# A change to a kernel

A Trainium2 kernel in Tile. Each change is traced through the code before it is run; then its result is given, and at the end why.

## The inputs

From the reference program:

~~~python
D_MODEL = 1024
BATCH = 1
SEQ = 512
DEPTH = 2
N_MIXERS = 4
D_FF = 2816
EPS = 1e-6
S5_GROUP = 16
S5_GROUPS = D_MODEL // S5_GROUP
S5_STATE = 64
DT_MIN = 1e-3
DT_MAX = 1e-1
CONV_W = 31
GM_CHUNK = 128
GM_E = 2 * D_MODEL
GM_HEADS = 8
HEAD_DIM = 64
AT_HEADS = D_MODEL // HEAD_DIM
PATTERNS = ((128, 1), (512, 4), (2048, 16))
N_PATTERNS = len(PATTERNS)
BLOCK = 128
NUM_BUCKETS = 32
MAX_DISTANCE = 2048
kernel_name = "hybrid_interleaved_s5_conv_gmlp_dilated_attn"
~~~

The reference program's inputs, by name, type and shape:

~~~text
x: float32 [1, 512, 1024]
norm_pre: float32 [2, 3, 1024]
norm_post: float32 [2, 3, 1024]
ffn_w1: float32 [2, 2, 1024, 2816]
ffn_w3: float32 [2, 2, 1024, 2816]
ffn_w2: float32 [2, 2, 2816, 1024]
rel_bias: float32 [32, 48]
s5_w_in: float32 [1, 1024, 1024]
s5_a_re: float32 [1, 64, 64]
s5_a_im: float32 [1, 64, 64]
s5_log_dt: float32 [1, 64]
s5_b_re: float32 [1, 64, 64, 16]
s5_b_im: float32 [1, 64, 64, 16]
s5_c_re: float32 [1, 64, 16, 64]
s5_c_im: float32 [1, 64, 16, 64]
s5_d: float32 [1, 1024]
s5_w_glu: float32 [1, 1024, 1024]
s5_b_glu: float32 [1, 1024]
s5_w_out: float32 [1, 1024, 1024]
cv_w_in: float32 [1, 1024, 2048]
cv_b_in: float32 [1, 2048]
cv_dw: float32 [1, 31, 1024]
cv_dw_b: float32 [1, 1024]
cv_ln_g: float32 [1, 1024]
cv_ln_b: float32 [1, 1024]
cv_w_out: float32 [1, 1024, 1024]
cv_b_out: float32 [1, 1024]
gm_w_in: float32 [0, 1024, 4096]
gm_b_in: float32 [0, 4096]
gm_ln_g: float32 [0, 2048]
gm_ln_b: float32 [0, 2048]
gm_w_s: float32 [0, 8, 128, 128]
gm_b_s: float32 [0, 8, 128]
gm_w_out: float32 [0, 2048, 1024]
gm_b_out: float32 [0, 1024]
at_w_qkv: float32 [0, 1024, 9216]
at_w_out: float32 [0, 1024, 1024]
~~~

## The kernel

This version passes the check below. Parts that the changes do not touch are left out, as marked.

~~~python
from contextlib import ExitStack
import concourse.bass as bass
import concourse.tile as tile
from concourse import mybir
from concourse._compat import with_exitstack
F32 = mybir.dt.float32
F32R = mybir.dt.float32r
AF = mybir.ActivationFunctionType
ALU = mybir.AluOpType
P = 128
T = 512
NK = 8
NF = 22
EPS_SUM = 1024e-6
V_PRE, V_POST, V_BGLU, V_CBIN, V_DWB, V_LNG, V_LNB, V_CBOUT, V_DW = 0, 48, 96, 104, 120, 128, 136, 144, 152
CONV_W = 31
ND = 9
C_TAPS = (31, 31, None, None, None, None, None, 23)
NL = 2
S5_ORDER = "ktwpdocgl"
S5_WANT = (8, 9, 10, 11, 11, 11, 11, 11, 11)
BUD_D = (3, 8, 18, 18, 18, 18)
FFN_AHEAD = 4
PREP_UP, PREP_DOWN = 2.8, 2.7
PREP_FIRST = (4.5, 2.0, 0.0, 1.0)
S5_FIRST = 2
@with_exitstack
def trunk(ctx: ExitStack, tc: tile.TileContext, h, plan):
    nc = tc.nc
    PE, ACT, DVE, POOL = nc.tensor, nc.scalar, nc.vector, nc.gpsimd
    ctx.enter_context(tc.manual_schedule())
    cpool = ctx.enter_context(tc.tile_pool(name="cpool", bufs=1))
    pages = ctx.enter_context(tc.tile_pool(name="pages", bufs=39))
    rawp = ctx.enter_context(tc.tile_pool(name="rawp", bufs=3))
    statp = ctx.enter_context(tc.tile_pool(name="statp", bufs=2))
    tmpp = ctx.enter_context(tc.tile_pool(name="tmpp", bufs=5))
    psp = ctx.enter_context(tc.tile_pool(name="psp", bufs=8, space=bass.MemoryType.PSUM))
    count = [0]
    def nm(s):
        count[0] += 1
        return f"{s}{count[0]}"
    def page(dt=F32R):
        return pages.tile([P, 2, T], dt, tag="pg", name=nm("pg"))
    def flat(v):
        return v.rearrange("p a b -> p (a b)")
    def tmp():
        return tmpp.tile([P, T], F32, tag="tmp", name=nm("tmp"))
    def psum():
        return psp.tile([P, T], F32, tag="ps", name=nm("ps"))
    x = cpool.tile([P, NK, T], F32, name="x")
    vec = cpool.tile([P, h["vec"].shape[1]], F32, name="vec")
    gsc = cpool.tile([P, 96], F32, name="gsc")
    ones = cpool.tile([P, P], F32, name="ones")
    eps = cpool.tile([P, 1], F32, name="eps")
    lng = cpool.tile([P, 8], F32, name="lng")
    units = [h[name][i] for name, i in plan["units"]]
    NU = len(units)
    raws, halves = {}, {}
    ptr = {"dma": 0, "split": 0}
    lo_engine = [DVE]
    late = []
    def w_dma(n):
        while ptr["dma"] <= min(n, NU - 1):
            r = rawp.tile([P, 1024], F32, tag="raw", name=nm("raw"))
            nc.sync.dma_start(out=r, in_=units[ptr["dma"]])
            raws[ptr["dma"]] = r
            ptr["dma"] += 1
    def want(n):
        while ptr["split"] <= min(n, NU - 1):
            u = ptr["split"]
            w_dma(u)
            r = raws.pop(u)
            hi, lo = page(), page()
            hv, lv = hi.rearrange("p a b -> p (a b)"), lo.rearrange("p a b -> p (a b)")
            ACT.copy(hv, r)
            if lo_engine[0] is None:
                late.append((lv, r, hv))
            else:
                lo_engine[0].tensor_tensor(lv, r, hv.bitcast(F32), op=ALU.subtract)
            halves[u] = tuple(v.rearrange("p (k m) -> p k m", m=P) for v in (hv, lv))
            ptr["split"] += 1
            w_dma(u + 3)
    def want_late():
        while late:
            lv, r, hv = late.pop(0)
            DVE.tensor_tensor(lv, r, hv.bitcast(F32), op=ALU.subtract)
    def mm3(out, u, s, xh, xl, start, stop):
        hi, lo = halves[u]
        PE.matmul(out, lhsT=hi[:, s, :], rhs=xh, start=start, stop=False)
        PE.matmul(out, lhsT=hi[:, s, :], rhs=xl, start=False, stop=False)
        PE.matmul(out, lhsT=lo[:, s, :], rhs=xh, start=False, stop=stop)
    def stat(acc):
        ps = psum()
        PE.matmul(ps[:, : acc.shape[1]], lhsT=ones, rhs=acc, start=True, stop=True)
        return ps[:, : acc.shape[1]]
    def rsqrt_steps(ps, y, add=True):
        n = y.shape[1]
        y0, u = tmp()[:, :n], tmp()[:, :n]
        ACT.activation(y0, ps, AF.Abs_reciprocal_sqrt, bias=eps if add else 0.0)
        return [
            lambda: DVE.scalar_tensor_tensor(u, y0, -0.5, y0, op0=ALU.mult, op1=ALU.mult),
            lambda: DVE.scalar_tensor_tensor(u, ps, EPS_SUM if add else 0.0, u, op0=ALU.add, op1=ALU.mult),
            lambda: DVE.scalar_tensor_tensor(y, u, 1.5, y0, op0=ALU.add, op1=ALU.mult),
        ]
    def rsqrt(ps, y):
        for f in rsqrt_steps(ps, y):
            f()
    def stat_tile():
        return statp.tile([P, T], F32, tag="acc", name=nm("acc"))
    def y_tile():
        return statp.tile([P, T], F32, tag="y", name=nm("y"))
    bg = {q: [] for q in "DPKT"}
    cost, credit = [0.0], [0.0]
    def tick(q, budget):
        for stage in "TK":
            now, bg[stage] = bg[stage], []
            for g in now:
                if next(g, StopIteration) is not StopIteration:
                    bg[stage].append(g)
        credit[0] += budget
        while bg[q] and credit[0] > 0:
            before = cost[0]
            done = next(bg[q][0], StopIteration)
            if done is StopIteration:
                bg[q].pop(0)
            elif done == "wait":
                break
            credit[0] -= cost[0] - before
        if not bg[q]:
            credit[0] = 0.0
    def flush():
        while any(bg.values()):
            for q in "DP":
                tick(q, 100.0)
    FULL = slice(0, T)
    HALVES = (slice(0, T // 2), slice(T // 2, T))
    def split_hi(k, cs, xn, pre):
        ACT.activation(xn[k][:, 0, cs], x[:, k, cs], AF.Copy, scale=gsc[:, pre + k : pre + k + 1])
    def x_square(k, cs, acc2):
        sq = tmp() if k else acc2
        ACT.activation(sq[:, cs], x[:, k, cs], AF.Square)
        return sq
    def x_plus(sq, cs, acc2):
        if sq is not acc2:
            DVE.tensor_tensor(acc2[:, cs], acc2[:, cs], sq[:, cs], op=ALU.add)
    def split_lo(k, cs, xn, pre):
        g = gsc[:, pre + k : pre + k + 1]
        DVE.scalar_tensor_tensor(
            xn[k][:, 1, cs], x[:, k, cs], g, xn[k][:, 0, cs].bitcast(F32), op0=ALU.mult, op1=ALU.subtract
        )
    def entry_step(k, cs, xn, u0, ps4, outs=range(4)):
        for j in outs:
            mm3(ps4[j][:, cs], u0 + j, k, xn[k][:, 0, cs], xn[k][:, 1, cs], k == 0, k == NK - 1)
    def start(pre):
        xn = [page() for _ in range(NK)]
        acc2 = stat_tile()
        ps4 = [psum() for _ in range(4)]
        for i in range(11):
            PE.matmul(ps4[2][:, :P], lhsT=ones, rhs=ones, start=True, stop=True)
        pieces = []
        for u in range(2):
            hi, lo = (flat(page()) for _ in range(2))
            pieces.append((raws.pop(u), hi, lo))
            halves[u] = tuple(v.rearrange("p (k m) -> p k m", m=P) for v in (hi, lo))
        ptr["split"] = 2
        def split_part(u, n):
            r, hi, lo = (v[:, T * n : T * n + T] for v in pieces[u])
            ACT.copy(hi, r)
            DVE.tensor_tensor(lo, r, hi.bitcast(F32), op=ALU.subtract)
        def part_hi(k):
            ACT.activation(xn[k][:, 0, :], x[:, k, :], AF.Copy, scale=gsc[:, pre + k : pre + k + 1])
        def squares(k):
            if k == 0:
                ACT.activation(acc2, x[:, k, :], AF.Square)
            else:
                sq = tmp()
                ACT.activation(sq, x[:, k, :], AF.Square)
                POOL.tensor_tensor(acc2, acc2, sq, op=ALU.add)
        for k in range(NK):
            part_hi(k)
            split_lo(k, FULL, xn, pre)
            if k in (0, 4):
                split_part(0, k // 4)
                split_part(1, k // 4)
            entry_step(k, FULL, xn, 0, ps4, (0, 1))
            if k:
                squares(k - 1)
        want(2)
        squares(NK - 1)
        want(3)
        for j in (2, 3):
            for k in range(NK):
                entry_step(k, FULL, xn, 0, ps4, (j,))
        return {"xn": xn, "ps": ps4, "acc2": acc2, "u": 0}
    def entry_norm(e, carry=False):
        ps = stat(e["acc2"])
        e["y"] = y_tile()
        rsqrt(ps, e["y"])
        if carry:
            e["acc"] = stat_tile()
            DVE.tensor_scalar(e["acc"], ps, EPS_SUM, EPS_SUM / P, op0=ALU.add, op1=ALU.mult)
    def proj(u0, nk, rhs, post, nl, pre, xn, bias=None, lead=None, carried=None, defer=True):
        acc = stat_tile() if carried is None else carried
        acc2 = stat_tile()
        hp = [page(F32) for _ in range(4)]
        hs = [hp[m // 2][:, m % 2, :] for m in range(NK)]
        un = u0 + nk
        def unit(m, k):
            return u0 + (m * nk + k) // 8, (m * nk + k) % 8
        def product(m, k, ps, cs):
            u, s = unit(m, k)
            mm3(ps, u, s, rhs[k][:, 0, cs], rhs[k][:, 1, cs], k == 0, k == nk - 1)
        def evac(m, ps, cs):
            plus(square(m, ps, cs), cs)
        def square(m, ps, cs):
            sq = tmp() if m or carried is not None else acc
            ACT.activation(sq[:, cs], ps, AF.Square, bias=0.0 if bias is None else bias[:, m : m + 1])
            return sq
        def plus(sq, cs):
            if sq is not acc:
                DVE.tensor_tensor(acc[:, cs], acc[:, cs], sq[:, cs], op=ALU.add)
        def copy(m, ps, cs):
            if bias is None:
                DVE.tensor_copy(hs[m][:, cs], ps)
            else:
                DVE.tensor_scalar(hs[m][:, cs], ps, bias[:, m : m + 1], None, op0=ALU.add)
# ... lines 227 to 239 left out
        for m in range(0 if lead is None else 4, NK - nl):
            ps = psum()
            for k in range(nk):
                if k == 0 or unit(m, k)[1] == 0:
                    want(min(unit(m, k)[0] + 2, un - 1))
                product(m, k, ps, FULL)
                if k == 1 and pend:
                    evac(*pend)
                    copy(*pend)
# ... lines 249 to 259 left out
        A, B = HALVES
# ... lines 261 to 269 left out
        for i, (m, k) in enumerate((m, k) for m in last for k in range(nk)):
# ... lines 271 to 281 left out
            product(m, k, psb[m], B)
            if k == nk - 1 and m != NK - 1:
                evac(m, psb[m], B)
                copy(m, psb[m], B)
# ... lines 286 to 289 left out
        def scaled(cs, k):
            ts[cs.start, k] = t = tmp()
            DVE.tensor_tensor(t[:, cs], hs[k][:, cs], y[:, cs], op=ALU.mult)
        def added(cs, k):
            t = ts.pop((cs.start, k))
            DVE.scalar_tensor_tensor(
                x[:, k, cs], t[:, cs], gsc[:, post + k : post + k + 1], x[:, k, cs], op0=ALU.mult, op1=ALU.add
            )
            if pre is not None:
                split_hi(k, cs, xn, pre)
                if not defer:
                    sqs[cs.start, k] = x_square(k, cs, acc2)
            else:
                (nc.sync, nc.scalar)[k % 2].dma_start(out=h["out"][:, k, cs], in_=x[:, k, cs])
        side, sqs = [], {}
        at = (2, 5, 5, 6) if pre is None else (4, 4, 4, 5)
        for s in range(len(todo) + 2):
            if s < len(todo):
                if s == NK:
                    while side:
                        side.pop(0)()
                scaled(*todo[s])
            if side:
                side.pop(0)()
            if 1 <= s <= len(todo):
                added(*todo[s - 1])
            if pre is not None and s == at[0]:
                sq = square(NK - 1, pb, B)
            if s == at[1]:
                plus(sq, B)
                if pre is None:
                    copy(NK - 1, pb, B)
            if pre is not None and s == at[2]:
                sb = stat(acc[:, B])
            if pre is not None and s == at[3]:
                copy(NK - 1, pb, B)
            if s >= 2 and pre is not None:
                cs, k = todo[s - 2]
                split_lo(k, cs, xn, pre)
                if s == 2:
                    want_late()
                if not defer:
                    x_plus(sqs.pop((cs.start, k)), cs, acc2)
                entry_step(k, cs, xn, un, ps4)
            if pre is None and s == at[0]:
                sq = square(NK - 1, pb, B)
            if pre is None and s == at[2]:
                sb = stat(acc[:, B])
            if s == at[3]:
                side = rsqrt_steps(sb, y[:, B], carried is None)
        if pre is not None and defer:
            want(un + 4)
            for k in range(NK):
                x_plus(x_square(k, FULL, acc2), FULL, acc2)
        return {"xn": xn, "ps": ps4, "acc2": acc2, "u": un} if pre is not None else None
    def ffn(e, post, pre, defer=True):
        u0, xn = e["u"], e["xn"]
        g = []
        def evac(m, pa, pb):
            a = tmp()
            DVE.tensor_tensor(a, pa, e["y"], op=ALU.mult)
            ACT.activation(a, a, AF.Silu)
            DVE.tensor_tensor(a, pb, a, op=ALU.mult)
            t = page()
            ACT.copy(t[:, 0, :], a)
            DVE.tensor_tensor(t[:, 1, :], a, t[:, 0, :].bitcast(F32), op=ALU.subtract)
            g.append(t)
        pend = None
        want(u0 + 6)
        for m in range(2, NF):
            pa, pb = psum(), psum()
            for j, ps in enumerate((pa, pb)):
                want(u0 + 2 * m + j)
                for k in range(NK):
                    mm3(ps, u0 + 2 * m + j, k, xn[k][:, 0, :], xn[k][:, 1, :], k == 0, k == NK - 1)
                    if m == 2 and j == 0 and k == 4:
                        entry_norm(e, True)
                    if k == 3:
                        n = 2 * m - 4 + j
                        tick("D", PREP_FIRST[n] if n < len(PREP_FIRST) else PREP_UP)
            if FFN_AHEAD and m > 2:
                want(u0 + 2 * m + FFN_AHEAD)
            if m == 2:
# ... lines 373 to 381 left out
    if any(k == "s5" for k, _ in plan["subs"]):
        drp = ctx.enter_context(tc.tile_pool(name="drp", bufs=1, space=bass.MemoryType.DRAM))
        tab_d = drp.tile([8, P, 3584], F32, name="tab_d")
        f_d = drp.tile([256, P], F32, name="f_d")
        u_d = drp.tile([8, P, T], F32, name="u_d")
        y_d = drp.tile([8, P, T], F32, name="y_d")
        m4 = cpool.tile([P, 32], F32, name="m4")
    def s5_params(tb, F):
        scr = [page(F32).rearrange("p a (b n) -> p (a b) n", n=32) for _ in range(2)]
        ident = tmp()[:, :P]
        prm = tmp()[:, :96]
# ... lines 393 to 396 left out
        free = [s[:, j, :] for s in scr for j in range(32)]
        def new():
            return free.pop()
        def tt(a, b, op, o=None):
            cost[0] += 0.18
            o = new() if o is None else o
            DVE.tensor_tensor(o, a, b, op=op)
            return o
        def ts(a, c, op, c2=None, op2=None, o=None):
            cost[0] += 0.18
            o = new() if o is None else o
            if op2 is None:
                DVE.tensor_scalar(o, a, c, None, op0=op)
            else:
                DVE.tensor_scalar(o, a, c, c2, op0=op, op1=op2)
            return o
        def stt(a, c, b, op, op2, o=None):
            cost[0] += 0.18
            o = new() if o is None else o
            DVE.scalar_tensor_tensor(o, a, c, b, op0=op, op1=op2)
            return o
        M, A, S = ALU.mult, ALU.add, ALU.subtract
        MAGIC = 12582912.0
        def rnd(v):
            ts(v, MAGIC, A, o=v)
            return ts(v, MAGIC, S, o=v)
        def give(*vs):
            free.extend(vs)
        def exp(v, o):
            c = ts(v, -104.0, ALU.max, 89.0, ALU.min)
# ... lines 427 to 477 left out
        def cmul(a, b, o):
            t1, t2 = tt(a[0], b[0], M), tt(a[1], b[1], M)
            t3, t4 = tt(a[0], b[1], M), tt(a[1], b[0], M)
            tt(t1, t2, S, o=o[0])
            tt(t3, t4, A, o=o[1])
            give(t1, t2, t3, t4)
            return o
# ... lines 485 to 488 left out
        tt(dt, ai, M, o=v)
        cs, sn = new(), new()
# ... lines 491 to 506 left out
        tt(mag, cs, M, o=a1[0])
        tt(mag, sn, M, o=a1[1])
# ... lines 509 to 513 left out
        tt(mag, mag, M, o=mag)
        tt(mag, mag, M, o=m4)
# ... lines 516 to 518 left out
        tt(den, t2, A, o=den)
        DVE.reciprocal(den, den)
        f = (new(), new())
        tt(nr, ar, M, o=f[0])
# ... lines 523 to 525 left out
        tt(nr, ai, M, o=t2)
# ... lines 527 to 538 left out
        def turned():
            pst = [psum() for _ in range(2)]
            for a in range(2):
                PE.transpose(pst[a][:, :P], F[:, a * P : a * P + P], ident)
            bg["T"].append(store(pst))
            return
            yield
        def store(pst):
            ft = tmp()[:, :256].rearrange("p (a c) -> p a c", a=2)
            for a in range(2):
                DVE.tensor_copy(ft[:, a, :], pst[a][:, :P])
            nc.sync.dma_start(out=f_d.rearrange("(a r) c -> r a c", a=2), in_=ft)
            yield
        bg["K"].append(turned())
    def s5_turn(tb):
        def double(src, w, er, ei, n):
            re, im = src[:, 0, :, :n], src[:, 1, :, :n]
            cost[0] += 6 * max(0.15, 0.09 + er.shape[1] * n * 0.00105)
            for o, a, b in zip(w, (re, im, re, im), (er, ei, ei, er)):
                DVE.tensor_tensor(o[:, :, :n], a, b, op=ALU.mult)
            for d, op in enumerate((ALU.subtract, ALU.add)):
                DVE.tensor_tensor(src[:, d, :, n : 2 * n], w[2 * d][:, :, :n], w[2 * d + 1][:, :, :n], op=op)
        H, wp = page(F32).rearrange("p r (q c) -> p r q c", c=16), flat(page(F32))
        w = [wp[:, 256 * a : 256 * a + 256].rearrange("p (q c) -> p q c", c=8) for a in range(4)]
        DVE.memset(H[:, 0, :, 0:1], 1.0)
# ... lines 564 to 570 left out
        def begin(i):
            E = page(F32).rearrange("p r (q c) -> p r q c", q=4)
            ACT.copy(E[:, :, :, 0:16], H[:, :, 4 * i : 4 * i + 4, :])
            return E
        nxt = begin(0)
        for i in range(8):
            E = nxt
            s = slice(4 * i, 4 * i + 4)
            for j in range(4, 7):
                n = 1 << j
                er, ei = (v[:, j, s].unsqueeze(2).to_broadcast([P, 4, n]) for v in (tb["er"], tb["ei"]))
                double(E, w, er, ei, n)
                if j == 5 and i < 7:
                    nxt = begin(i + 1)
                yield
            nc.sync.dma_start(out=tab_d[i, :, 2048:3072], in_=flat(E.rearrange("p r q c -> p r (q c)")))
    def s5_in():
        M, A, S = ALU.mult, ALU.add, ALU.subtract
        def load(i):
            bt, fb = page(F32), page(F32)
            nc.sync.dma_start(out=flat(bt), in_=h["s5b"][i, :, :1024])
            for t in range(4):
                src = f_d[t * 64 + i * 8 : t * 64 + i * 8 + 8, :].rearrange("r c -> (r c)")
                nc.sync.dma_start(out=flat(fb)[32 * t : 32 * t + 32, :], in_=src.partition_broadcast(32))
            return bt, fb
        nxt = load(0)
        yield
        for i in range(8):
            bt, fb = nxt
            if i < 7:
                nxt = load(i + 1)
            t = page(F32)
            DVE.tensor_tensor(t[:, 0, :], fb[:, 1, :], bt[:, 1, :], op=M)
            DVE.tensor_tensor(t[:, 1, :], fb[:, 1, :], bt[:, 0, :], op=M)
# ... lines 605 to 613 left out
    def s5_ops(tb, F, tiles):
        M, A, S = ALU.mult, ALU.add, ALU.subtract
        Fv = F.rearrange("p (t i r q) -> p t i r q", t=4, i=8, r=2)
        quads = lambda z: z.rearrange("p (q k g) -> p q k g", q=4, k=4)
        qms, bx, mms, cbs = [page(F32) for _ in range(2)], page(F32), page(F32), page(F32)
        q4s = [v.rearrange("p (r q g) -> p r q g", r=2, q=4) for v in tb["q4"]]
        wk = flat(page(F32))
        for v in qms + [bx, mms]:
            POOL.memset(flat(v), 0.0)
# ... lines 623 to 628 left out
        def load(i):
            v, d = cbs[:, 0, 256 * (i % 2) :][:, :256], cbs[:, 1, 128 * (i % 4) :][:, :128]
            nc.sync.dma_start(out=v, in_=h["s5b"][i, :, 1024:1280])
            nc.sync.dma_start(out=d, in_=h["s5b"][i, :, 1280:])
            return v.rearrange("p (n q f) -> p n q f", n=4, q=4), d.rearrange("p (q g) -> p q g", q=4)
        busy = []
        def kernels(i, d, qm):
            ps = psum()
            busy.clear()
            for q in range(4):
                for r in range(2):
                    PE.matmul(
                        ps[:, q * P : q * P + P],
                        lhsT=bx[:, r, q * P : q * P + P],
# ... lines 643 to 645 left out
                    )
            bg["T"].append(toeplitz(i, d, ps))
            return
            yield
        def toeplitz(i, d, ps):
            mm = mms[:, i % 2, :]
            mv, pv = quads(mm), quads(ps)
            DVE.tensor_tensor(pv[:, :, 0, :], pv[:, :, 0, :], d, op=A)
            cost[0] += 0.3
            yield
            for t in range(4):
                s = slice(32 * t, 32 * t + 32)
                ACT.copy(mv[s, :, t:4, :], pv[s, :, 0 : 4 - t, :])
            nc.sync.dma_start(out=tab_d[i, :, 3072:3584], in_=mm)
            yield
        nxt = load(tiles[0])
        yield
        for i in tiles:
# ... lines 664 to 698 left out
            yield
            while busy:
                yield "wait"
            busy.append(i)
            for s, f in groups:
                ACT.copy(
                    bx[s].rearrange("p r (q k g) -> p (r q) k g", q=4, k=4)[:, :, :, f],
                    bb[s].rearrange(rq).unsqueeze(2).to_broadcast([64, 8, 4, 16]),
                )
            bg["K"].append(kernels(i, d, qm))
            yield
    def s5_prep():
        def params():
            p0, p1 = (flat(page(F32)) for _ in range(2))
            F, tb = p0[:, 640:896], {}
            for j, n in enumerate(("ar", "ai", "nar", "nai")):
# ... lines 715 to 719 left out
            yield from s5_params(tb, F)
            bg["D"].append(s5_turn(tb))
            bg["D"].append(s5_ops(tb, F, range(S5_FIRST)))
            bg["P"].append(s5_ops(tb, F, range(S5_FIRST, 8)))
            bg["P"].append(s5_in())
        bg["D"].append(params())
        next(bg["D"][0])
    def s5(e, post, pre):
        u0, xn = e["u"], e["xn"]
        M, A, D = ALU.mult, ALU.add, ALU.subtract
# ... lines 730 to 732 left out
        def load(i, parts):
            if not 0 <= i <= 7:
                return
            for a in parts:
                v = page(F32)
                w = 512 if a == 3 else 1024
                nc.sync.dma_start(out=flat(v)[:, :w], in_=tab_d[i, :, 1024 * a : 1024 * a + w])
                tabs.setdefault(i, {})[a] = v.rearrange("p r (q s) -> p r q s", q=4)
        def stacked(d):
            return d.rearrange("(t f) (q c) -> (f q) t c", t=4, q=4)
        def stack(i):
            if i <= 7:
                u = tmp()
                DVE.tensor_tensor(u, banks.pop(i), e["y"], op=M)
                nc.sync.dma_start(out=stacked(u_d[i]), in_=quad(u))
        def unstack(i):
            if i <= 7:
                nc.sync.dma_start(out=tabs[i][3][:, 1].rearrange("p q c -> p (q c)"), in_=u_d[i])
        def inputs(i):
            p, mu = tabs[i][0], tabs[i][3]
            wk[i] = [quad(psum()) for _ in range(2)]
            for r, b in enumerate(wk[i]):
                for j in range(4):
                    PE.matmul(b[:, j, :], lhsT=p[:, r, j, :], rhs=mu[:, 1, j, :], start=True, stop=True)
        def decay(i):
            if i <= 7:
                cf[i] = stat_tile()
                ACT.copy(quad(cf[i])[:, :, 1:], m4[:, 4 * i : 4 * i + 4].unsqueeze(2).to_broadcast([P, 4, n]))
                POOL.memset(quad(cf[i])[:, :, 0:1], 0.0)
        def turn(i):
            b0, b1 = wk[i]
            c, s = tabs[i][2][:, 0], tabs[i][2][:, 1]
            X, Y = (page(F32).rearrange("p r (q c) -> p r q c", q=4) for _ in range(2))
            DVE.tensor_tensor(X[:, 0], b0, c, op=M)
            DVE.tensor_tensor(Y[:, 0], b1, s, op=M)
            POOL.tensor_tensor(X[:, 0], X[:, 0], Y[:, 0], op=A)
            DVE.tensor_tensor(X[:, 1], b1, c, op=M)
            DVE.tensor_tensor(Y[:, 1], b0, s, op=M)
            DVE.tensor_tensor(X[:, 1], X[:, 1], Y[:, 1], op=D)
            wk[i] = X, Y
        def scan(i):
            X, Y = wk[i]
            f = cf.pop(i)
            for r in range(2):
                DVE.tensor_tensor_scan(
                    Y[:, r].rearrange("p q c -> p (q c)"), f, X[:, r].rearrange("p q c -> p (q c)"), 0.0, op0=M, op1=A
                )
        def back(i):
            X, Y = wk.pop(i)
            c, s = (tabs[i][2][:, r, :, :n] for r in range(2))
            S = page(F32).rearrange("p r (q c) -> p r q c", q=4)
            st[i] = S, X
            for v in (S, X):
                POOL.memset(v[:, :, :, 0:1], 0.0)
            POOL.tensor_tensor(S[:, 0, :, 1:], Y[:, 0, :, :n], c, op=M)
            DVE.scalar_tensor_tensor(X[:, 0, :, 1:], Y[:, 1, :, :n], -1.0, s, op0=M, op1=M)
            DVE.tensor_tensor(S[:, 1, :, 1:], Y[:, 0, :, :n], s, op=M)
            DVE.tensor_tensor(X[:, 1, :, 1:], Y[:, 1, :, :n], c, op=M)
        def outputs(i):
            q, mu = tabs[i][1], tabs[i][3]
            del tabs[i]
            S = st.pop(i)
            ps = psum()
            for j in range(4):
                o = ps[:, j * P : j * P + P]
                PE.matmul(o, lhsT=mu[:, 0, j, :], rhs=mu[:, 1, j, :], start=True, stop=False)
                for r in range(2):
                    for v in S:
                        PE.matmul(o, lhsT=q[:, r, j, :], rhs=v[:, r, j, :], start=False, stop=r == 1 and v is S[1])
            return ps
        def gelu(i, ps):
            ys[i] = tmp()
            ACT.activation(ys[i], ps, AF.Gelu_apprx_tanh)
        def y_out(i):
            if i >= 0:
                nc.sync.dma_start(out=y_d[i], in_=ys.pop(i))
        def y_in(i):
            if i >= 0:
                if i % 2 == 0:
                    yf[i], yf[i + 1] = (lambda v: (v[:, 0, :], v[:, 1, :]))(page(F32))
                nc.sync.dma_start(out=quad(yf[i]), in_=stacked(y_d[i]))
        def parts(i):
            if i >= 0:
                t = yhl[i] = page()
                ACT.copy(t[:, 0, :], yf[i])
                DVE.tensor_tensor(t[:, 1, :], yf[i], t[:, 0, :].bitcast(F32), op=D)
        banks = {j: e["ps"][j] for j in range(4)}
        cf = {}
        def win(j, norm=False):
            want(u0 + j)
            banks[j] = psum()
            for k in range(NK):
                mm3(banks[j], u0 + j, k, xn[k][:, 0, :], xn[k][:, 1, :], k == 0, k == NK - 1)
                if norm and k == 0:
                    entry_norm(e)
        g0 = u0 + 8
        def glu_step(j0, bank, k):
            if k >= 0:
                for j in range(4):
                    glu_part(j0, bank, j, k)
        def glu_part(j0, bank, j, k):
            mm3(bank[j], g0 + j0 + j, k, yhl[k][:, 0, :], yhl[k][:, 1, :], k == 0, k == NK - 1)
# ... lines 835 to 841 left out
        stack(1)
        unstack(0)
        unstack(1)
        win(5)
        stack(2)
# ... lines 847 to 850 left out
        for s in range(9):
# ... lines 852 to 855 left out
            if s == 3:
                g4.extend(psum() for _ in range(4))
            if s:
                back(s - 1)
            y_out(s - 2)
            load(s + 2, (0,))
            unstack(s + 2)
            load(s + 2, (2,))
            load(s + 1, (1,))
# ... lines 865 to 867 left out
            for c in S5_ORDER:
                if c == "t" and s <= 7:
                    turn(s)
                if c == "p":
# ... lines 872 to 876 left out
                if c == "d":
                    decay(s + 1)
                if c == "c" and s <= 7:
                    scan(s)
                if c == "g":
                    glu_step(0, g4, s - 3)
                if c == "o" and s:
                    po = outputs(s - 1)
                if c == "l" and s:
                    gelu(s - 1, po)
        z = []
        def gates(bank, j0):
            sg = {}
            for j in range(j0, j0 + 5):
                if j < j0 + 4:
                    sg[j] = tmp()
                    ACT.activation(sg[j], bank[j - j0], AF.Sigmoid, bias=vec[:, V_BGLU + j : V_BGLU + j + 1])
                    DVE.tensor_tensor(sg[j], sg[j], yf[j], op=M)
                if j > j0:
                    v, t = sg.pop(j - 1), page()
                    ACT.copy(t[:, 0, :], v)
                    DVE.tensor_tensor(t[:, 1, :], v, t[:, 0, :].bitcast(F32), op=D)
                    z.append(t)
        y_out(7)
        parts(6)
        want(g0 + 5)
        y_in(7)
        want(g0 + 7)
        h4.extend(psum() for _ in range(4))
        glu_step(0, g4, 6)
        for j in range(4):
            for k in range(4 if j == 3 else 5):
                glu_part(4, h4, j, k)
        parts(7)
        glu_step(0, g4, 7)
        ACT.preload_act_table(AF.Sigmoid)
        gates(g4, 0)
        for j in range(4):
            for k in range(4 if j == 3 else 5, NK):
                glu_part(4, h4, j, k)
        want(g0 + 11)
        gates(h4, 4)
        return proj(
            u0 + 16, NK, z, post, NL, pre, [page() for _ in range(NK)], lead=lambda s: (FULL, s) if s < NK else None
        )
    if any(k == "conv" for k, _ in plan["subs"]):
        drc = ctx.enter_context(tc.tile_pool(name="drc", bufs=1, space=bass.MemoryType.DRAM))
        z_d = drc.tile([8, P, T], F32, name="z_d")
        c_d = drc.tile([8, P, T], F32, name="c_d")
    def conv(e, post, pre):
        u0, xn = e["u"], e["xn"]
        M, A, S = ALU.mult, ALU.add, ALU.subtract
        nat = lambda v: v.rearrange("p (c t) -> p t c", t=4)
        per = lambda v: v.rearrange("p (t c) -> p t c", t=4)
        quad = lambda v: v.rearrange("p (q c) -> p q c", q=4)
        cp = [page(F32) for _ in range(4)]
        cs = [cp[i // 2][:, i % 2, :] for i in range(NK)]
        nk = stat_tile()
        zs, ops = {}, {}
        queue = []
        fin = []
        def dw(i, w):
            return vec[:, V_DW + 31 * i + w : V_DW + 31 * i + w + 1]
        def gate(i, pa, pb):
            y = e["y"]
            a, b = tmp(), tmp()
            DVE.tensor_tensor(b, pb, y, op=M)
            ACT.activation(b, b, AF.Sigmoid, bias=vec[:, V_CBIN + 8 + i : V_CBIN + 9 + i])
            DVE.tensor_tensor(a, pa, y, op=M)
            bi = vec[:, V_CBIN + i : V_CBIN + i + 1]
            if C_TAPS[i] is None:
                DVE.scalar_tensor_tensor(a, a, bi, b, op0=A, op1=M)
                nc.sync.dma_start(out=z_d[i], in_=a)
                z = pages.tile([P, 4, P + 8], F32, tag="pg", name=nm("pg"))
                DVE.memset(z[:, :, 0:8], 0.0)
                src = z_d[i].rearrange("(q f) (t c) -> t f q c", q=4, t=4)
                for t in range(4):
                    nc.sync.dma_start(out=z[32 * t : 32 * t + 32, :, 8:], in_=src[t])
                zs[i] = z
                return
            z = flat(page(F32))
            DVE.memset(z[:, 0:32], 0.0)
            DVE.scalar_tensor_tensor(nat(z[:, 32:544]), per(a), bi, per(b), op0=A, op1=M)
            fp = flat(page(F32))
            f = [fp[:, :T], fp[:, T:]]
            queue.append(taps_dve(i, z, C_TAPS[i], f))
            if C_TAPS[i] < CONV_W:
                diagonals(z, C_TAPS[i])
                parts.extend(f)
        def taps_dve(i, z, n, acc):
            for w in range(n):
                v = z[:, 2 + w : 2 + w + T]
                a = acc[w % 2]
                if w == 0 and i == NK - 1:
                    DVE.scalar_tensor_tensor(nat(a), nat(v), dw(i, w), per(nk), op0=M, op1=A)
                elif w == 0:
# ... lines 973 to 978 left out
            if n == CONV_W:
                DVE.tensor_tensor(per(cs[i]), nat(acc[0]), nat(acc[1]), op=A)
                fin.append(lambda: shifted(i))
            yield
        def diagonals(z, n):
            ps = psum()
            for w in range(n, CONV_W):
                PE.matmul(
                    ps,
                    lhsT=dg[:, (w - n) * P : (w - n + 1) * P],
                    rhs=z[:, 2 + w : 2 + w + T],
                    start=w == n,
                    stop=w == CONV_W - 1,
                )
            parts.append(ps)
        parts = []
        def shifted(i):
            if i == 0:
                ps = psum()
                PE.matmul(ps, lhsT=ones, rhs=cs[0], start=True, stop=True)
                fin.append(lambda: shift(ps))
            fin.append(lambda: sums_of(i))
        def shift(ps):
            ACT.activation(nk, ps, AF.Copy, scale=-1.0 / P)
            have.append(0)
        have = []
        seen = []
        def sums_of(i):
            if not have:
                fin.append(lambda: sums_of(i))
                return
            if C_TAPS[i] is None:
                DVE.scalar_tensor_tensor(cs[i], cs[i], vec[:, V_DWB + i : V_DWB + i + 1], nk, op0=A, op1=A)
            else:
                DVE.tensor_tensor(cs[i], cs[i], nk, op=A)
            sq = tmp()
            ACT.activation(sq, cs[i], AF.Square)
            seen.append((cs[i], sq))
        def sum_up(c, sq, halves, last=False):
            for n in halves:
                for j, v in enumerate((c, sq)):
                    PE.matmul(
                        ps12[n][:, 256 * j : 256 * j + 256],
                        lhsT=ones,
                        rhs=v[:, HALVES[n]],
                        start=not added[n] and j == 0,
                        stop=last,
                        skip_group_check=True,
                    )
                added[n] += 1
        def add_sums():
            if seen and not ps12:
                ps12.extend(psum() for _ in range(2))
            while seen:
                sum_up(*seen.pop(0), range(2))
        ps12, added = [], [0, 0]
        def operators(i):
            t = C_TAPS[:i].count(None)
            op = []
            for a in range(5):
                v = flat(page(F32))
                n = min(1024, 4 * ND * P - 1024 * a)
                nc.sync.dma_start(out=v[:, :n], in_=h["toep"][t, :, 1024 * a : 1024 * a + n])
                op += [v[:, P * d : P * d + P] for d in range(n // P)]
            ops[i] = op
        def banded(i):
            z, op = zs.pop(i), ops.pop(i)
            ps = psum()
            for q in range(4):
                for d in range(ND):
                    PE.matmul(
                        ps[:, q * P : q * P + P],
                        lhsT=op[ND * q + d],
                        rhs=z[:, q, 8 - d : 8 - d + P],
                        start=d == 0,
                        stop=d == ND - 1,
                    )
            return i, ps
        def unstack(i, ps):
            c = page(F32)[:, 0, :]
            ACT.copy(c, ps)
            back.append((i, c))
        def fetch():
            while back:
                i, c = back.pop()
                dst = c_d[i].rearrange("(q f) (t c) -> t f q c", q=4, t=4)
                for t in range(4):
                    nc.sync.dma_start(out=dst[t], in_=quad(c[32 * t : 32 * t + 32, :]))
                nc.sync.dma_start(out=cs[i], in_=c_d[i])
                fin.append(lambda: shifted(i))
        def step(n):
            while n and queue:
                if next(queue[0], StopIteration) is StopIteration:
                    queue.pop(0)
                else:
                    n -= 1
        def finish():
            now, fin[:] = list(fin), []
            for f in now:
                f()
        banks = [i for i in range(NK) if C_TAPS[i] is None]
        back, done = [], None
        pend = None
        want(u0 + 7)
        operators(banks[0])
        for i in range(2, NK):
            want(u0 + 2 * i + 1)
            pa, pb = psum(), psum()
            for j, ps in enumerate((pa, pb)):
                for k in range(NK):
                    mm3(ps, u0 + 2 * i + j, k, xn[k][:, 0, :], xn[k][:, 1, :], k == 0, k == NK - 1)
                    if i == 2 and j == 0 and k == 4:
                        entry_norm(e)
                if j == 0 and i - 2 in banks:
                    done = banded(i - 2)
            add_sums()
            if i - 1 in banks and i > 3:
                operators(i - 1)
            want(u0 + 2 * i + (3 if i < NK - 1 else 5))
            if i == 2:
                ACT.preload_act_table(AF.Sigmoid)
                for n in range(2):
                    gate(n, e["ps"][2 * n], e["ps"][2 * n + 1])
            else:
                gate(*pend)
                fetch()
            pend = i, pa, pb
            finish()
            if i == NK - 1:
                dg = flat(page(F32))
                nc.sync.dma_start(out=dg[:, : (CONV_W - C_TAPS[i]) * P], in_=h["diag"])
            step(BUD_D[i - 2])
            if done:
                unstack(*done)
                done = None
        done = banded(banks[-1])
        gate(*pend)
        fetch()
        finish()
        add_sums()
        before, fin[:] = list(fin), []
        unstack(*done)
        fetch()
        finish()
        step(10)
        for f in before:
            f()
        step(10)
        add_sums()
        finish()
        while queue:
            step(4)
        ACT.preload_act_table(AF.Abs_reciprocal_sqrt)
        add_sums()
        q, v, y0, w = tmp(), tmp(), tmp(), tmp()
        yp = page(F32)
        y, my = yp[:, 0, :], yp[:, 1, :]
        cz = cs[NK - 1]
        for n, c in enumerate(HALVES):
            t = slice(2 * n, 2 * n + 2)
            DVE.tensor_tensor(nat(parts[1])[:, t], nat(parts[0])[:, t], nat(parts[1])[:, t], op=A)
            DVE.tensor_tensor(per(cz)[:, t], nat(parts[1])[:, t], nat(parts[2])[:, t], op=A)
            ACT.activation(w[:, c], cz[:, c], AF.Square)
            sum_up(cz, w, (n,), True)
        def newton(n):
            c = HALVES[n]
            return [
                lambda: DVE.scalar_tensor_tensor(w[:, c], y0[:, c], -0.5, y0[:, c], op0=M, op1=M),
                lambda: DVE.scalar_tensor_tensor(w[:, c], v[:, c], EPS_SUM, w[:, c], op0=A, op1=M),
                lambda: DVE.scalar_tensor_tensor(y[:, c], w[:, c], 1.5, y0[:, c], op0=A, op1=M),
                lambda: DVE.scalar_tensor_tensor(my[:, c], ps12[n][:, :256], 1.0 / 1024, y[:, c], op0=M, op1=M),
            ]
        first = newton(0)
        for n, c in enumerate(HALVES):
            ACT.activation(q[:, c], ps12[n][:, :256], AF.Square, scale=1.0 / 32)
            if n:
                first.pop(0)()
            DVE.tensor_tensor(v[:, c], ps12[n][:, 256:], q[:, c], op=S)
            ACT.activation(y0[:, c], v[:, c], AF.Abs_reciprocal_sqrt, bias=eps)
# ... lines 1158 to 1160 left out
        side = newton(1)
        rhs = [page() for _ in range(NK)]
        todo = [(c, k) for c in HALVES for k in range(NK)]
        def lead(s):
            if s < len(todo):
                c, k = todo[s]
                DVE.tensor_tensor(cs[k][:, c], cs[k][:, c], y[:, c], op=M)
                if side:
                    side.pop(0)()
                DVE.tensor_tensor(cs[k][:, c], cs[k][:, c], my[:, c], op=S)
                ACT.activation(
# ... lines 1172 to 1178 left out
        return proj(
            u0 + 16, NK, rhs, post, NL, pre, [page() for _ in range(NK)], bias=vec[:, V_CBOUT : V_CBOUT + 8], lead=lead
        )
    DVE.memset(ones, 1.0)
    DVE.memset(eps, EPS_SUM)
    nc.scalar.dma_start(out=vec[:, :48], in_=h["vec"][:, :48])
    ACT.preload_act_table(AF.Square)
    def x_dma(k):
        nc.sync.dma_start(out=x[:, k, :], in_=h["x"][:, k, :])
    raws.update((u, rawp.tile([P, 1024], F32, tag="raw", name=nm("raw"))) for u in range(2))
    ptr["dma"] = 2
    x_dma(0)
    for n in range(2):
        for u in range(2):
            s = slice(T * n, T * n + T)
            nc.sync.dma_start(out=raws[u][:, s], in_=units[u][:, s])
        for k in range(1, 4) if n == 0 else range(4, NK):
            x_dma(k)
# ... lines 1197 to 1218 left out
def lay_out(inputs, subs):
    import numpy as np
    a = {k: np.asarray(v) for k, v in inputs.items()}
    h, units = {}, []
    def cols(v):
        return v.reshape(-1, P).T
    def square(w):
        return np.ascontiguousarray(w.reshape(-1, P, w.shape[1] // P, P).transpose(2, 1, 0, 3)).reshape(-1, P, 1024)
    for kind, idx in subs:
        i, s = divmod(idx, 3)
        if kind == "ffn":
            j = s // 2
            w13 = np.stack([square(a["ffn_w1"][i, j]), square(a["ffn_w3"][i, j])], 1).reshape(44, P, 1024)
            w2 = a["ffn_w2"][i, j].reshape(NF, P, NK, P).transpose(2, 0, 1, 3).reshape(22, 8, P, P)
            h[f"w13_{idx}"] = w13
            h[f"w2_{idx}"] = np.ascontiguousarray(w2.transpose(0, 2, 1, 3)).reshape(22, P, 1024)
            units += [(f"w13_{idx}", n) for n in range(44)] + [(f"w2_{idx}", n) for n in range(22)]
        elif kind == "s5":
            mix = (np.arange(NK)[:, None] * P + np.arange(P).reshape(4, 32).T.reshape(1, P)).reshape(-1)
            for n in ("w_in", "w_glu", "w_out"):
                w = a["s5_" + n][0]
                w = w if n == "w_in" else w[mix]
                h["s5_" + n] = square(w if n == "w_out" else w[:, mix])
                units += [("s5_" + n, m) for m in range(8)]
            two = lambda v: v[0].reshape(32, 2, 64).transpose(1, 2, 0).reshape(P, 32)
            dt = np.broadcast_to(a["s5_log_dt"][:, :, None], (1, 64, 64))
            h["s5p"] = np.concatenate([two(a["s5_a_re"]), two(a["s5_a_im"]), two(dt)], 1)
            nat = np.zeros((4, 2, 64, 32, 16), np.float32)
            bt = np.zeros((2, 4, 2, 16, 32, 2, 64), np.float32)
            dd = a["s5_d"][0].reshape(32, 2, 16)
            d = np.zeros((4, 2, 16, 32, 2, 16), np.float32)
            for r, n in enumerate(("re", "im")):
                b = a["s5_b_" + n][0].reshape(32, 2, 64, 16)
                c = a["s5_c_" + n][0].reshape(32, 2, 16, 64)
                for g in range(2):
                    nat[r, g] = c[:, g].transpose(2, 0, 1)
                    nat[2 + r, g] = b[:, g].transpose(1, 0, 2)
                    bt[r, :, g, :, :, g, :] = b[:, g].transpose(2, 0, 1)[None]
            for g in range(2):
                for k in range(16):
                    d[:, g, k, :, g, k] = dd[:, g, k][None]
            nat = np.concatenate([nat.reshape(4, P, 8, 64).transpose(2, 1, 0, 3).reshape(8, P, 256), d.reshape(P, 8, 128).transpose(1, 0, 2)], 2)
            bt = bt.reshape(2, P, 8, 512)
            h["s5b"] = np.concatenate(
                [bt.transpose(2, 1, 0, 3).reshape(8, P, 1024), nat], 2
            )
            h["ident"] = np.eye(P, dtype=np.float32)
        else:
            w = square(a["cv_w_in"][0]).reshape(2, 8, P, 1024)
            h["cv_w_in"] = np.ascontiguousarray(w.transpose(1, 0, 2, 3)).reshape(16, P, 1024)
            h["cv_w_out"] = square(a["cv_w_out"][0])
            units += [("cv_w_in", m) for m in range(16)] + [("cv_w_out", m) for m in range(8)]
            toep = np.zeros((NK, 4, 32, 4, ND, 4, 32), np.float32)
            taps = a["cv_dw"][0].reshape(CONV_W, NK, 4, 32)
            f = np.arange(32)
            for dl in range(ND):
                for t in range(4):
                    for t2 in range(4):
                        w = 30 - (4 * dl + t2 - t)
                        if 0 <= w < CONV_W:
                            toep[:, t, f, :, dl, t2, f] = taps[w].transpose(2, 0, 1)
            toep = toep.reshape(NK, P, 4 * ND * P)
            n = CONV_W - C_TAPS[-1]
            diag = np.zeros((P, n, P), np.float32)
            f = np.arange(P)
            diag[f, :, f] = a["cv_dw"][0][-n:, -P:].T
            h["diag"] = diag.reshape(P, n * P)
            h["toep"] = toep[[i for i in range(NK) if C_TAPS[i] is None]]
    parts = [cols(a["norm_pre"].reshape(-1)), cols(a["norm_post"].reshape(-1))]
    parts.append(cols(a["s5_b_glu"][0].reshape(NK, 4, 32).transpose(0, 2, 1)))
    parts += [cols(a[n][0]) for n in ("cv_b_in", "cv_dw_b", "cv_ln_g", "cv_ln_b", "cv_b_out")]
    parts.append(a["cv_dw"][0].reshape(CONV_W, NK, P).transpose(2, 1, 0).reshape(P, NK * CONV_W))
    h["vec"] = np.ascontiguousarray(np.concatenate(parts, 1))
    xt = a["x"][0].reshape(T // 4, 4, NK, P).transpose(3, 2, 1, 0)
    h["x"] = np.ascontiguousarray(xt).reshape(P, NK, T)
    return h, {"units": units, "subs": subs}
SUBS = [("ffn", 0), ("s5", 1), ("ffn", 2), ("ffn", 3), ("conv", 4), ("ffn", 5)]
def kernel(**inputs):
    import numpy as np
    import concourse.bacc as bacc
    from concourse.bass_utils import run_bass_kernel_spmd
    arrays, plan = lay_out(inputs, SUBS)
    nc = bacc.Bacc("TRN2", target_bir_lowering=False, num_devices=1)
    h = {n: nc.dram_tensor(n, v.shape, mybir.dt.from_np(v.dtype), kind="ExternalInput").ap() for n, v in arrays.items()}
    h["out"] = nc.dram_tensor("out", (P, NK, T), F32, kind="ExternalOutput").ap()
    with tile.TileContext(nc) as tc:
        trunk(tc, h, plan)
    r = run_bass_kernel_spmd(nc, [arrays], core_ids=[0])
    o = r.results[0]["out"].reshape(P, NK, 4, T // 4).transpose(3, 2, 1, 0)
    return np.ascontiguousarray(o).reshape(1, T, 1024)
~~~

## The check

Each version is built for the chip and then run in the instruction-level simulator with its race detector on. The run must end, and the outputs must be finite and agree with the reference within bounds. A version can fail by a data race, a semaphore race, a deadlock, NaN or inf, wrong values, a read of memory that it has not written, or a refusal by the build. The simulator fills memory that was never written with NaN and refuses most reads of bytes that still belong to an earlier tile. Tile gives a tile its slot at its first write; tiles of one tag take their slots in the order in which the code first writes them, while other ready work may be reordered; a deadlock over slots is found when the kernel is built. The race detector takes semaphore waits and drains, with what follows from them, as order. Queue order serves between TensorE's matmuls and transposes, except in the row-tile case below; on another engine it does not order a compute instruction's write after an earlier compute instruction's read, whatever the distance. It also counts as data races, when nothing orders them, two engines on one PSUM bank and 32-partition quadrant, reads included; two matmuls from different row tiles of one tiling mode into one bank and quadrant; and two Pool instructions in which different Q7 cores both read or both write the same 16 partitions, the cores being counted from each operand's start partition. A wait on an engine's compute instruction covers its earlier compute instructions. Most reads of SBUF or PSUM bytes last written under another tensor's name are refused, padding included.

## Change 1, to the kernel above

~~~diff
--- before.py
+++ after.py
@@ -59,6 +59,8 @@
     ptr = {"dma": 0, "split": 0}
     lo_engine = [DVE]
     late = []
+    def blocks(v):
+        return v.rearrange("p (b h k m) -> p b k h m", b=2, h=2, k=4)
     def w_dma(n):
         while ptr["dma"] <= min(n, NU - 1):
             r = rawp.tile([P, 1024], F32, tag="raw", name=nm("raw"))
@@ -77,7 +79,7 @@
                 late.append((lv, r, hv))
             else:
                 lo_engine[0].tensor_tensor(lv, r, hv.bitcast(F32), op=ALU.subtract)
-            halves[u] = tuple(v.rearrange("p (k m) -> p k m", m=P) for v in (hv, lv))
+            halves[u] = tuple(blocks(v) for v in (hv, lv))
             ptr["split"] += 1
             w_dma(u + 3)
     def want_late():
@@ -86,9 +88,9 @@
             DVE.tensor_tensor(lv, r, hv.bitcast(F32), op=ALU.subtract)
     def mm3(out, u, s, xh, xl, start, stop):
         hi, lo = halves[u]
-        PE.matmul(out, lhsT=hi[:, s, :], rhs=xh, start=start, stop=False)
-        PE.matmul(out, lhsT=hi[:, s, :], rhs=xl, start=False, stop=False)
-        PE.matmul(out, lhsT=lo[:, s, :], rhs=xh, start=False, stop=stop)
+        PE.matmul(out, lhsT=hi[:, s // 4, s % 4], rhs=xh, start=start, stop=False)
+        PE.matmul(out, lhsT=hi[:, s // 4, s % 4], rhs=xl, start=False, stop=False)
+        PE.matmul(out, lhsT=lo[:, s // 4, s % 4], rhs=xh, start=False, stop=stop)
     def stat(acc):
         ps = psum()
         PE.matmul(ps[:, : acc.shape[1]], lhsT=ones, rhs=acc, start=True, stop=True)
@@ -161,7 +163,7 @@
         for u in range(2):
             hi, lo = (flat(page()) for _ in range(2))
             pieces.append((raws.pop(u), hi, lo))
-            halves[u] = tuple(v.rearrange("p (k m) -> p k m", m=P) for v in (hi, lo))
+            halves[u] = tuple(blocks(v) for v in (hi, lo))
         ptr["split"] = 2
         def split_part(u, n):
             r, hi, lo = (v[:, T * n : T * n + T] for v in pieces[u])
@@ -1284,6 +1286,9 @@
             diag[f, :, f] = a["cv_dw"][0][-n:, -P:].T
             h["diag"] = diag.reshape(P, n * P)
             h["toep"] = toep[[i for i in range(NK) if C_TAPS[i] is None]]
+    for n in {n for n, _ in units}:
+        w = h[n].reshape(-1, P, 2, 4, 2, 64).transpose(0, 1, 2, 4, 3, 5)
+        h[n] = np.ascontiguousarray(w).reshape(-1, P, 1024)
     parts = [cols(a["norm_pre"].reshape(-1)), cols(a["norm_post"].reshape(-1))]
     parts.append(cols(a["s5_b_glu"][0].reshape(NK, 4, 32).transpose(0, 2, 1)))
     parts += [cols(a[n][0]) for n in ("cv_b_in", "cv_dw_b", "cv_ln_g", "cv_ln_b", "cv_b_out")]
~~~

### Trace

1. The diff, in its order.
 - A helper `blocks(v)` is added: the view `"p (b h k m) -> p b k h m"` with b=2, h=2, k=4.
 - `want` stores `blocks(hv)` and `blocks(lv)` in `halves[u]` instead of a `[P, 8, 128]` view. It touches two pages of tag `pg`, with no new tile.
 - `mm3` takes `hi[:, s // 4, s % 4]` and the same for `lo` as stationary operand. The output banks, moving operands and start/stop flags are untouched.
 - `start` stores `blocks` views for units 0 and 1.
 - `lay_out` permutes the columns of every array named in `units`, once per name.

2. Shapes of the view. `hv` is `hi.rearrange("p a b -> p (a b)")` of a `[P, 2, 512]` page, so it is 1024 elements wide. With b·h·k = 16, m = 64. The steps in elements are b: 512, h: 256, k: 64, m: 1. After the permutation the shape is `[128, 2, 4, 2, 64]`. Indexing with `[:, s // 4, s % 4]` leaves `[128, 2, 64]` with steps 256 and 1, starting at 512·(s//4) + 64·(s%4).

3. First, middle and last s.
 - s=0: start 0, runs 0–63 and 256–319.
 - s=3: start 192, runs 192–255 and 448–511.
 - s=4: start 512, runs 512–575 and 768–831.
 - s=7: start 704, runs 704–767 and 960–1023.
 No run leaves the 1024-element page, and the eight values of s cover 1024 elements once each.

4. Does the host write what this view reads? The old position of slice s, column c is 128s + c. `h[n].reshape(-1, P, 2, 4, 2, 64)` reads that as (unit, partition, b, k, h, m), with s = 4b + k and c = 64h + m. `transpose(0, 1, 2, 4, 3, 5)` gives (unit, partition, b, h, k, m), so the new position is 512b + 256h + 64k + m. For s=5, c=70: b=1, k=1, h=1, m=6 gives 512+256+64+6 = 838. The view for s=5 starts at 576, and its column 70 (h=1, m=6) is at 576+256+6 = 838. They match, and the h-outer, m-inner walk restores the order 0..127 of output partitions.

5. Is any weight permuted twice or missed? The loop is over `{n for n, _ in units}`, a set, so `w13_0` with its 44 units is permuted once. It stands after the loop over `subs`, so all of `w13_*`, `w2_*`, `s5_w_in`, `s5_w_glu`, `s5_w_out`, `cv_w_in` and `cv_w_out` are built by then. Each is `(units, P, 1024)`: `square` ends in `reshape(-1, P, 1024)`, w13 in `reshape(44, P, 1024)`, w2 in `reshape(22, P, 1024)`, and cv_w_in in `reshape(16, P, 1024)`. The final `reshape(-1, P, 1024)` restores each shape, so `units = [h[name][i] ...]` indexes as before. The dtype stays float32.

6. Is an array permuted that something else reads in natural order? `toep`, `diag`, `s5b`, `s5p`, `ident`, `vec` and `x` are not in `units`. The loop variables `n` and `w` overwrite earlier ones. The `parts` lines that follow use `a`, comprehension-local `n` and `NK`, and `plan` takes `units` and `subs`. Nothing there needs the old `w`.

7. Who else indexes `halves`? Printed readers: only `mm3`, via `hi, lo = halves[u]`. `entry_step`, `product`, `win`, `glu_part`, conv's input loop and ffn's printed loop all call `mm3`. Parts of proj and ffn are left out, and what they hold is not guessed at.

8. The split in halves at the start is the place where a wrong grouping would bite. `split_part(u, n)` writes columns 512n to 512n+511 of hi and lo, n=0 at k=0 and n=1 at k=4. Does an early `mm3` read the second half?
 - k=0..3: `s // 4` = 0, and step 3 shows runs ending at 511 at the latest. All of it is written by `split_part(0, 0)` and `split_part(1, 0)`, which come before `entry_step(0, ...)`.
 - k=4: `s // 4` = 1, runs within 512–1023, after `split_part(u, 1)`.
 Had h been outside b, k=0 would have read column 512 early; with b outermost it does not.

9. The DMAs for units 0 and 1 copy `raws[u][:, s] <- units[u][:, s]` with s = 512n..512n+511. Source and destination use the same flat columns of the already permuted array. ACT.copy and the DVE subtract are elementwise on flat columns, so hi and lo take the same permutation as raw, and `lo = r - hi` still pairs equal positions. The late list in `want` carries flat `lv, r, hv` too.

10. Is the new stationary operand legal? It lies in SBUF, with partitions from dim 0 stepping one row and 128 of them. The later dims are [256, 2] and [1, 64], both element steps inside the 4 KiB page. The Trainium skill's SBUF page describes an operand as one start address with step/count pairs in a 4-D layout, and takes only the partition from dim 0; two free dims fit. The largest step, 256, is far below the 16-bit limit. Start addresses are multiples of 64·4 bytes, so they are element aligned. The column count is 2·64 = 128, which equals the output's 128 partitions.

11. Does Fast Weight Load impose its uniform column step here? It requires a dtype other than FP32 and a column step for chunks of 32; the pages are F32R. For this 4-byte path the Trainium skill does not state whether a two-level column pattern has a special restriction. A builder that demanded exactly `[K, M]` would refuse the first `mm3`. No printed line shows such a demand, and every other printed stationary operand has one free dim, so the kernel offers no precedent either way. This remains the one open risk, not a finding.

12. Are the view operations acceptable? Grouped splits that permute, such as `"p (q k g) -> p q k g"` and `"p (c t) -> p t c"`, are already used on SBUF views. Partial indexing that leaves trailing dims appears in `tabs[i][2][:, 0]`. The five-dim view is never itself an operand; only the three-dim slice is.

13. Dependences. Each `mm3` read lies in the same page as before, and both writers of a whole page in `want` (ACT.copy for hi, DVE for lo) write all 1024 columns. Any conservative span of a strided read, 320 elements from its start, stays inside its 512-column half: 192+320 = 512 for s=3, and 704+320 = 1024 for s=7. So unit 0's reads at k=3 gain no overlap with the second-half writes issued at k=4. No instruction, tile, bank or tag use is added, so slot order and PSUM bank use are as before, and no wait has gone.

14. Accumulation. The start/stop flags and the sequence hi·xh, hi·xl, lo·xh are unchanged, and each output element sums the same products in the same order. The full 128 output partitions are written, so all four quadrants are covered as before.

15. Weighing. Layout, early-half reads, bounds and races all close. The riskiest new access is `lhsT=hi[:, s // 4, s % 4]`. Its values close by `transpose(0, 1, 2, 4, 3, 5)`, and its early reads by b being the outermost group in `blocks`. What could still stop it is a builder refusal of a stationary operand with two free dims, for which nothing printed speaks. The forecast is a pass.

Verdict before the run: it passes the check (chance of passing: 84 in 100).

### Result

The version was refused by the build.

~~~text
AssertionError: matmul: the stationary operand (lhsT) lowers to [[1024, 128], [256, 2], [1, 64]], which must be a [K, M] pattern with exactly one free dimension (got 3 dims including the partition dim); slice or rearrange lhsT so its free dims merge (the compiler back end: "RHS AP can only have one free dimension")
  line 1207, in trunk: e = start(subs[0][1] * 8)
  line 187, in start: entry_step(k, FULL, xn, 0, ps4, (0, 1))
  line 155, in entry_step: mm3(ps4[j][:, cs], u0 + j, k, xn[k][:, 0, cs], xn[k][:, 1, cs], k == 0, k == NK - 1)
  line 91, in mm3: PE.matmul(out, lhsT=hi[:, s // 4, s % 4], rhs=xh, start=start, stop=False)
~~~

## Trying a fix

The message says that the first `mm3` hands over a stationary operand with pairs [256, 2] and [1, 64] after the partition pair [1024, 128], where exactly one free dimension is allowed. They come from `hi[:, s // 4, s % 4]`: in `blocks`, h steps 256 and m spans 64, so the four k runs lie between a slice's two halves and cannot merge. Step 11 left this as an open risk. The `lo` operand has the same slip. A repair must restore 128 adjacent columns per slice before the matmul. The split already rewrites every weight, so it can read the raw tile through `blocks` and write hi and lo in plain order, in `want` and `split_part` alike. Two 64-column matmuls would instead need column tiles for F32R.

~~~diff
--- before.py
+++ after.py
@@ -62,4 +62,7 @@
     def blocks(v):
         return v.rearrange("p (b h k m) -> p b k h m", b=2, h=2, k=4)
+    def parted(r, hi, lo, n):
+        plain = lambda v: v.rearrange("p (b k h m) -> p b k h m", b=2, h=2, k=4)[:, n]
+        return blocks(r)[:, n], plain(hi), plain(lo)
     def w_dma(n):
         while ptr["dma"] <= min(n, NU - 1):
@@ -75,10 +78,12 @@
             hi, lo = page(), page()
             hv, lv = hi.rearrange("p a b -> p (a b)"), lo.rearrange("p a b -> p (a b)")
-            ACT.copy(hv, r)
-            if lo_engine[0] is None:
-                late.append((lv, r, hv))
-            else:
-                lo_engine[0].tensor_tensor(lv, r, hv.bitcast(F32), op=ALU.subtract)
-            halves[u] = tuple(blocks(v) for v in (hv, lv))
+            for b in range(2):
+                rb, hb, lb = parted(r, hv, lv, b)
+                ACT.copy(hb, rb)
+                if lo_engine[0] is None:
+                    late.append((lb, rb, hb))
+                else:
+                    lo_engine[0].tensor_tensor(lb, rb, hb.bitcast(F32), op=ALU.subtract)
+            halves[u] = tuple(v.rearrange("p (k m) -> p k m", m=P) for v in (hv, lv))
             ptr["split"] += 1
             w_dma(u + 3)
@@ -89,7 +94,7 @@
     def mm3(out, u, s, xh, xl, start, stop):
         hi, lo = halves[u]
-        PE.matmul(out, lhsT=hi[:, s // 4, s % 4], rhs=xh, start=start, stop=False)
-        PE.matmul(out, lhsT=hi[:, s // 4, s % 4], rhs=xl, start=False, stop=False)
-        PE.matmul(out, lhsT=lo[:, s // 4, s % 4], rhs=xh, start=False, stop=stop)
+        PE.matmul(out, lhsT=hi[:, s, :], rhs=xh, start=start, stop=False)
+        PE.matmul(out, lhsT=hi[:, s, :], rhs=xl, start=False, stop=False)
+        PE.matmul(out, lhsT=lo[:, s, :], rhs=xh, start=False, stop=stop)
     def stat(acc):
         ps = psum()
@@ -164,8 +169,8 @@
             hi, lo = (flat(page()) for _ in range(2))
             pieces.append((raws.pop(u), hi, lo))
-            halves[u] = tuple(blocks(v) for v in (hi, lo))
+            halves[u] = tuple(v.rearrange("p (k m) -> p k m", m=P) for v in (hi, lo))
         ptr["split"] = 2
         def split_part(u, n):
-            r, hi, lo = (v[:, T * n : T * n + T] for v in pieces[u])
+            r, hi, lo = parted(*pieces[u], n)
             ACT.copy(hi, r)
             DVE.tensor_tensor(lo, r, hi.bitcast(F32), op=ALU.subtract)
~~~

Each stationary operand is again 128 adjacent columns, so the refused pattern is gone. The two halves of each split write columns 0–511 and 512–1023, whose raw reads stay in the same halves, and no tile is added. The new risk is the raw operand's three free dims, 4, 2 and 64; ACT copies with three are already printed, and for `tensor_tensor` the count should fit its 3-D patterns. A pass is likely. Chance of passing: 88 in 100.

The patched version passed the check.

The run confirms that one free dim per `lhsT` satisfies the build, and that the splits through `parted` give right values; no hunk was run alone, nor the version on a chip. The patch cures the fault for the check. It gives up `blocks` as the stationary view, and each split in `want` takes four instructions instead of two. The permutation could also have been undone in `lay_out`. "the four k runs lie between a slice's two halves" is false: three runs, 192 elements, lie between them. "A repair must restore 128 adjacent columns per slice" is stricter than the message, which asks for one free dimension; 128 columns at one constant step also form one.

## Why change 1 failed

The rule is the builder's and comes from its message: after the partition dim, a matmul's stationary operand must lower to one free dimension. Two dims like these, [256, 2] and [1, 64], merge only where the outer step equals the inner step times the inner count. Before the change the view `"p (k m) -> p k m"` gave `hi[:, s, :]` adjacent columns, and that protected these lines. The host permutation and the view agreed in value; only the operand's form was refused.

On a chip. The build refuses this version, so no program exists and nothing reaches a chip.

The trace in hindsight. Step 10 went wrong. It worked out the shape and steps correctly, then closed with "two free dims fit", taking the general layout of an SBUF operand as enough for a stationary operand. The matmul's own rule for `lhsT` is narrower. Step 11 named the exact danger, "A builder that demanded exactly `[K, M]` would refuse the first `mm3`", and left it open, though it had seen that every other printed stationary operand has one free dim, as in `ones`, `p[:, r, j, :]` and `op[ND * q + d]`. The test still to make was whether the two dims merge: 64·1 is not 256, so they do not. Step 12 has a small slip: `"p (q k g) -> p q k g"` splits without permuting, and of its two examples only `"p (c t) -> p t c"` permutes. Steps 3, 4 and 8 recount correctly. The patched version keeps the permutation of steps 4 and 5, and its split writes the columns back in plain order before any matmul reads them.

To carry over. When a change gives a matmul's `lhsT` a new view, write out its step and count pairs and check that everything after the partition dim merges into one free dimension; fitting the general operand layout is not enough.
